# A change to a kernel

A Trainium2 kernel in raw Bass. Each change is traced through the code before it is run; then its result is given, and at the end why.

## The inputs

From the reference program:

~~~python
D_MODEL = 1024
BATCH = 1
SEQ = 1024
DEPTH = 1
RET_HEADS = 4
RET_HEAD_DIM = D_MODEL // 2 // RET_HEADS
RET_WIDTH = RET_HEADS * RET_HEAD_DIM
RET_CHUNK = 128
DN_HEADS = 4
DN_HEAD_DIM = D_MODEL // 2 // DN_HEADS
DN_WIDTH = DN_HEADS * DN_HEAD_DIM
DN_CHUNK = 64
CONV_WIDTH = 4
ROPE_THETA = 10000.0
N_GROUPS = 4
EXPERTS_PER_GROUP = 8
N_EXPERTS = N_GROUPS * EXPERTS_PER_GROUP
TOP_K = 2
D_EXPERT = D_MODEL // 2
N_MOD = 6
NORM_EPS = 1e-6
IN_COLS = 4 * RET_WIDTH + 4 * DN_WIDTH + 2 * DN_HEADS
GRID_W = 64
NA_HEAD_DIM = 64
NA_WIDTH = D_MODEL // 2
NA_HEADS = NA_WIDTH // NA_HEAD_DIM
NA_KH = 8
NA_KW = 16
GLA_HEADS = 4
GLA_VAL_WIDTH = D_MODEL - NA_WIDTH
GLA_DV = GLA_VAL_WIDTH // GLA_HEADS
GLA_DK = GLA_DV // 2
GLA_KEY_WIDTH = GLA_HEADS * GLA_DK
GLA_GATE_RANK = 16
GLA_GATE_NORM = 16.0
GLA_CHUNK = 64
D_MIX = NA_WIDTH + GLA_VAL_WIDTH
D_FF = 4 * D_MODEL
D_IN = sum(IN_SPLITS)
EPS = 1e-6
_drawn_inputs = setup_inputs
def setup_inputs(seed=0):
    out = dict(first_inputs(seed))
    for name, value in second_inputs(seed + 1).items():
        if name != "x":
            out[name + "_2"] = value
    return out
def setup_inputs(seed=0):
    import zlib
    import numpy as np
    out = dict(_drawn_inputs(seed))
    spreads = {}
    factors = {'dn_norm_w': 3.976,
     'norm2_w': 2.831,
     'b_group': 3.707,
     'b_expert': 5.624,
     'final_norm_w': 4.217,
     'ln_mix_g_2': 3.141,
     'na_rpb_2': 143.125,
     'gla_gate_bias_fwd_2': 4.309,
     'gla_gate_bias_bwd_2': 4.503,
     'gla_norm_g_2': 20.675,
     'ln_ff_g_2': 10.845,
     'ln_final_g_2': 21.625}
    for name, (base, spread) in spreads.items():
        noise = np.random.default_rng([zlib.crc32(name.encode()), seed]).standard_normal(out[name].shape)
        drawn = base * np.exp(spread * noise) if base else spread * noise
        out[name] = __import__('jax').numpy.asarray(drawn.astype(out[name].dtype))
    for name, factor in factors.items():
        out[name] = (out[name] * factor).astype(out[name].dtype)
    return out
~~~

## The kernel

This version passes the check below. Parts that the changes do not touch are left out, as marked.

~~~python
import itertools
import math
from collections import namedtuple
from contextlib import ExitStack
import numpy as np
import concourse.bass as bass
from concourse import mybir
F32 = mybir.dt.float32
I32 = mybir.dt.int32
U32 = mybir.dt.uint32
ALU = mybir.AluOpType
ACT = mybir.ActivationFunctionType
AX = mybir.AxisListType
ds = bass.ds
P = 128
T = 1024
D = 1024
NT = T // P
NK = D // P
# ... lines 20 to 25 left out
DC = 64
GROUPS, PER_GROUP = 4, 8
NE = GROUPS * PER_GROUP
DE = D // 2
FULLS = 2 * T // (P // 2 + 1)
BLOCKS = FULLS + NE // 2
ROWS, W = 16, 64
KH, KW = 8, 16
NAH, NAD = 8, 64
DK, DV = 64, 128
DFF = 4 * D
# ... lines 37 to 42 left out
KEPT = 6 * P + 2 + 8 + W
EARLY_AT, TABLES_AT, A_AT, N_AT, U_AT = 3584, 11136, 11904, 11904 + 32 * KB, 11904 + 64 * KB
def shape_constants():
# ... lines 46 to 54 left out
    c["behind"] = same & (j > i[None, :])
# ... lines 56 to 58 left out
    q = i % W
    start = np.clip(q - KW // 2, 0, W - KW)[:, None]
    k = np.arange(W)[None, :]
# ... lines 62 to 78 left out
        m.inc = (sem, step)
# ... lines 80 to 83 left out
    def up(self):
        self.made += 1
        return Mark(self.sem, self.made * self.step, self.step)
# ... lines 87 to 90 left out
class Program:
    def __init__(self, nc, ctx, io):
        self.nc, self.ctx, self.io, self.signals, self.named = nc, ctx, io, {}, {}
# ... lines 94 to 106 left out
    def on(self, names, loads="", gathers="", way=""):
        names, loads, gathers = names.split(), loads.split(), gathers.split()
        made = [self.flag(n + way) for n in names] + [self.flag(n + way, 16) for n in loads] + [self.flag(n + way, 16, new=True) for n in gathers]
        return namedtuple("Signals", names + loads + gathers)(*made)
    def retire(self, signals):
        for signal in signals:
            self.signals.pop(signal.name)
            if not signal.alone:
                self.spare[signal.step].append(signal)
    def area(self, name, shape, dtype=F32):
        self.named[name] = self.named.get(name, 0) + 1
        return self.nc.sbuf_tensor(f"{name}_{self.named[name]}", list(shape), dtype)
    def at(self, name, offset, *shape, dt=F32):
        self.named[name] = self.named.get(name, 0) + 1
        return self.nc.alloc_sbuf_tensor_at(f"{name}_{self.named[name]}", list(shape), dt, offset=MAP_BASE + offset)
    def meet(self, sync=True):
        nc = self.nc
        engines = (nc.tensor, nc.vector, nc.scalar, nc.gpsimd) + ((nc.sync,) if sync else ())
        for engine in engines:
            m = self.barrier.up()
            engine.drain().then_inc(*m.inc)
        for engine in engines:
            engine.wait_ge(*m)
class Areas:
    def __init__(self, k):
        self.k, self.ctx = k, ExitStack()
    def __enter__(self):
        return self
    def __call__(self, name, *shape, dt=F32):
        return self.ctx.enter_context(self.k.area(name, shape, dt))
    def __exit__(self, *failed):
        self.ctx.close()
def wide(ap, axis, n):
    shape = list(ap.shape)
    shape.insert(axis, n)
    return ap.unsqueeze(axis).broadcast_to(shape)
# ... lines 143 to 164 left out
def transposes(k, bank, src, n=4):
# ... lines 166 to 177 left out
def front_areas(k):
    f = front_at
    return Front(k.at("x_first", f(32), P, NT, D), [k.at(f"xn_first{n}", f(84 + 4 * n), P, D) for n in range(2)], k.at("x_scrap", f(92), P, D), k.at("ss_first", f(96), P, NT),
                 k.at("mod_acc", f(100), P, 6 * D), [k.at(f"wa{n}", f(124 + 8 * n), P, 2 * D) for n in range(RING)], k.at("cT", f(148), P, NK),
# ... lines 182 to 184 left out
def front(k, b, hT, affine, affine_rows, cols, gate2, ret_s, wz):
    s = k.on("acc_zero c_silu ada_step columns_made columns_out affine_ready squared eps_added rstd xn_ready turned_0 turned_1 half_0_out half_1_out projected "
             "rows_out_a rows_out_v angle_ready sine_made rest_made rest_out",
             "c_loaded pos_loaded ada_bias wa_0 wa_1 wa_2 x_got_0 x_got_1 x_got_2 x_got_3 w_0 w_1")
# ... lines 189 to 194 left out
    k.meet()
    k.retire(s)
def front_ada_load(k, s, b, q):
# ... lines 198 to 200 left out
    rows = k.io["w_ada"][q % NK * P:(q % NK + 1) * P, q // NK * 2 * D:(q // NK + 1) * 2 * D]
    k.nc.sync.dma_start(b.ring[n][:, :], rows).then_inc(*(s.wa_0, s.wa_1, s.wa_2)[n].up().inc)
def front_w_load(k, s, b, at):
    cols = k.io["w_in"][:, at * BANK:(at + 1) * BANK].rearrange("(k p) c -> p k c", p=P)
    k.nc.sync.dma_start(b.w[at % 2][:, :, :], cols).then_inc(*(s.w_0, s.w_1)[at % 2].up().inc)
def front_sync(k, s, b):
    sy, io = k.nc.sync, k.io
# ... lines 208 to 213 left out
    for n, got in enumerate((s.x_got_0, s.x_got_1, s.x_got_2, s.x_got_3)):
        rows = io["x"][2 * n * P:2 * (n + 1) * P, :].rearrange("(m p) c -> p m c", p=P)
        sy.dma_start(b.x[:, 2 * n:2 * (n + 1), :], rows).then_inc(*got.up().inc)
# ... lines 217 to 236 left out
def front_ada_vector(k, s, b, q):
# ... lines 238 to 243 left out
    part = b.acc[:, j * 2 * D:(j + 1) * 2 * D]
    v.scalar_tensor_tensor(part, b.ring[n][:, :], b.cT[:, q % NK:q % NK + 1], part, ALU.mult, ALU.add).then_inc(*s.ada_step.up().inc)
def front_vector(k, s, b, hT, affine, affine_rows, cols, gate2):
# ... lines 247 to 263 left out
    for at in range(4):
        for m in range(NT):
# ... lines 266 to 281 left out
            if at == 3 and m == 5:
                v.wait_ge(*s.rest_made(5))
                for n, dst in enumerate((b.gate1[0][:, :], b.gate1[1][:, :], gate2[:, 0:BANK], gate2[:, BANK:])):
                    v.tensor_copy(dst, k.bank[(5, 6, 7, 4)[n]][:, :]).then_inc(*V.up().inc)
# ... lines 286 to 293 left out
        src = k.bank[5 + 2 * (i % 2)][:, (f - 4) * P:(f - 3) * P]
# ... lines 295 to 299 left out
        src = k.bank[4 + 2 * (i % 2)][:, f * P:(f + 1) * P]
# ... lines 301 to 307 left out
def front_scalar(k, s, b, hT, affine):
# ... lines 309 to 314 left out
    for i in range(NT):
# ... lines 316 to 318 left out
        a.activation(b.scrap[:, :], b.x[:, i, :], ACT.Square, scale=D ** -0.5, accum_out=b.ss[:, i:i + 1]).then_inc(*s.squared.up().inc)
# ... lines 320 to 341 left out
def front_columns(k, b, bank, parts):
    for n, j in enumerate(parts):
        for f in range(NK):
            at = j * D + f * P
            t = k.nc.tensor.matmul(bank[:, n * NK + f:n * NK + f + 1], b.acc[:, at:at + P], k.c("ones")[:, 0:1], start=True, stop=True)
    return t
def front_tensor(k, s, b, hT):
# ... lines 349 to 354 left out
    for at in range(4):
        pe.wait_ge(*(s.w_0, s.w_1)[at % 2](at // 2 + 1))
# ... lines 357 to 370 left out
def front_rest(k, s, b, n):
    pe = k.nc.tensor
    if n == 0:
        pe.wait_ge(*s.ada_step(3 * NK))
        front_columns(k, b, k.bank[4], (3, 4))
        for j in range(2 * NK):
            at = (3 + j // NK) * D + j % NK
            t = pe.matmul(k.bank[4][:, 2 * NK + j:2 * NK + j + 1], b.acc[:, at:at + D - j % NK:NK], k.c("ones")[:, 0:1], start=True, stop=True)
# ... lines 379 to 381 left out
    for at, bank in (((2 * D, 5), (2 * D + BANK, 6), (5 * D, 7)), ((5 * D + BANK, 4),))[n]:
        pe.matmul(k.bank[bank][:, :], k.c("ones"), b.acc[:, at:at + BANK], start=True, stop=True).then_inc(*s.rest_made.up().inc)
def rotary_vector(k, s, b):
# ... lines 385 to 396 left out
    v.tensor_tensor(ang, wide(b.posf[:, :], 2, DH // 2), wide(k.c("inv_freq"), 1, NT), ALU.mult).then_inc(*V.up().inc)
# ... lines 398 to 404 left out
        src = ang
# ... lines 406 to 408 left out
            src = red
        v.wait_ge(*V.now())
        v.tensor_scalar(red, red, turn * two_pi, np.pi, ALU.add, ALU.min).then_inc(*V.up().inc)
        v.wait_ge(*V.now())
        v.tensor_scalar(red, red, -np.pi, None, ALU.max).then_inc(*s.angle_ready.up().inc)
Retention = namedtuple("Retention", "qk qkT t1 kw sT o ss state")
# ... lines 415 to 421 stand in the diff
def retention(k, s, f, hT, retT, z, wz, y_rows, rpb_rows, conv_s, conv_b):
    at = lambda name, kb, n: [k.at(f"r_{name}{j}", front_at(kb) + j * n * 4, P, n) for j in range(2)]
    b = Retention(at("qk", 68, 2 * BANK), at("qkT", 76, 2 * BANK), at("t1", 84, 2 * BANK), at("kw", 92, BANK), at("sT", 96, BANK), at("o", 100, BANK),
                  [k.at(f"r_ss{j}", front_at(158.5) + 32 * j, P, RH) for j in range(2)], k.at("r_state", front_at(104), P, BANK))
    zero = k.at("zero", front_at(158), P, P)
    retention_sync(k, s, zero, y_rows, rpb_rows, conv_s, conv_b)
    retention_vector(k, s, b, f)
    retention_gpsimd(k, s, b, f, zero)
# ... lines 430 to 447 stand in the diff
    for m in range(NT):
        if m >= 2:
            pe.wait_ge(*s.z_out(m - 1))
        for f in range(NK):
            t = pe.matmul(k.bank[6 + m % 2][:, :], hT[:, f, m * P:(m + 1) * P], wz[:, f, :], start=f == 0, stop=f == NK - 1)
            if f == NK - 1:
# ... lines 454 to 462 left out
def retention_rows(b, f, n, i):
# ... lines 464 to 466 left out
    return x[:, :, 0, :], x[:, :, 1, :], y, t4, wide(f.cos[:, i, :], 1, 2 * RH), wide(f.sin[:, i, :], 1, 2 * RH)
# ... lines 468 to 470 left out
def retention_vector_tile(k, s, b, f, n):
# ... lines 472 to 474 left out
    for i in range(n, NT, 2):
# ... lines 476 to 487 left out
        v.tensor_tensor(heads(b.kw[n][:, :]), heads(b.qk[n][:, BANK:]), wide(k.c("ret_key"), 2, DH), ALU.mult).then_inc(*s.key_ready.up().inc)
# ... lines 489 to 503 left out
        v.tensor_tensor(heads(b.o[n][:, :]), heads(bank[1][:, :]), wide(k.c("ret_out"), 2, DH), ALU.mult).then_inc(*s.o_taken.up().inc)
# ... lines 505 to 518 left out
def retention_gpsimd(k, s, b, f, zero):
    g = k.nc.gpsimd
    g.memset(zero[:, :], 0.0).then_inc(*s.zeroed.up().inc)
# ... lines 522 to 556 left out
        src = bank[2][:, :].rearrange("p (h t) -> p h t", h=RH)
# ... lines 558 to 598 left out
def channels_load(k, s, wbuf, w, col0, n):
    cols = w[:, col0 + n * P:col0 + (n + 1) * P].rearrange("(k p) c -> p k c", p=P)
    k.nc.sync.dma_start(wbuf[n % 2][:, :, :], cols).then_inc(*(s.w_0, s.w_1)[n % 2].up().inc)
def channels_tensor(k, s, wbuf, xT, n, evacuated):
    pe = k.nc.tensor
    pe.wait_ge(*(s.w_0, s.w_1)[n % 2](n // 2 + 1))
# ... lines 605 to 610 left out
CONV_SIGNALS = ("ab_made ab_out ab_turned ab_taken a_ready neg_rate soft_part g_ready g_sums gcum_ready tail_ready g_exp beta_ready "
# ... lines 612 to 614 left out
def delta_conv_areas(k):
    f = front_at
    return Conv([k.at(f"w_qkv{n}", f(124 + 4 * n), P, NK, P) for n in range(2)], k.at("conv_w", f(132), P, 12, 4),
                [k.at(f"conv_raw{n}", f(48 + 4.25 * n), P, T + 3) for n in range(2)], [k.at(f"conv_out{n}", f(57 + 4 * n), P, T) for n in range(2)],
                k.at("w_ab", f(132.25), P, NK, 2 * RH), k.at("abT", f(65), P, T), [k.at(f"conv_sq{h}", f(69 + 2 * h), P, 4, P) for h in range(2)],
                k.at("conv_ss", f(73), P, 2 * RH, NT), k.at("ab", f(73.25), P, NT, 2 * RH), k.at("alog", f(132.75), P, RH), k.at("dt_bias", f(132.75) + 32, P, RH),
# ... lines 621 to 627 stand in the diff
    channels_load(k, s, b.wbuf, io["w_in"], 4 * BANK, 0)
    sy.dma_start(b.cw[:, :, :], io["conv"]).then_inc(*s.taps_loaded.up().inc)
    sy.dma_start(b.alog[:, :], spread(io["a_log"], RH)).then_inc(*s.a_log_loaded.up().inc)
    sy.dma_start(b.dtb[:, :], spread(io["dt_bias"], RH)).then_inc(*s.dt_loaded.up().inc)
# ... lines 632 to 655 stand in the diff
    for p in range(PAIRS):
        b3 = b.bias[:, p, :].rearrange("p (r c) -> p r c", c=W)
        g.tensor_tensor(b3, b3, wide(k.c("window"), 1, 2 * KH - 1), ALU.add).then_inc(*s.bias_ready.up().inc)
Conv = namedtuple("Conv", "wbuf cw raw conv wab abT sq ss ab alog dtb dnw u0 u1 u2 bias")
def thin_side(h, rows):
    return slice(h * P // 2, h * P // 2 + rows)
def thin_projection(k, w, xT, rows, bank):
    for f in range(NK):
        for h in range(2):
            t = k.nc.tensor.matmul(k.bank[bank + h][thin_side(h, rows), :], w[:, f, :], xT[:, f, h * BANK:(h + 1) * BANK], start=f == 0, stop=f == NK - 1)
    return t
def delta_conv_tensor(k, s, b, hT, d):
    pe = k.nc.tensor
    pe.wait_ge(*s.w_ab_loaded(1))
# ... lines 670 to 689 left out
            for h, out in enumerate((s.half_0_out, s.half_1_out)):
                if j >= 2:
                    pe.wait_ge(*out(j - 1))
                transposes(k, k.bank[4 + 2 * (j % 2) + h], b.conv[j % 2][:, h * BANK:(h + 1) * BANK]).then_inc(*s.channels_turned.up().inc)
def delta_conv_half(k, dtok, j, h):
# ... lines 695 to 703 stand in the diff
        a.activation(b.abT[side, h * BANK:(h + 1) * BANK], k.bank[h][side, :], ACT.Copy).then_inc(*s.ab_out.up().inc)
    a.wait_ge(*s.ab_taken(2))
    a.activation(d.beta[:, :, :], b.ab[:, :, RH:], ACT.Sigmoid).then_inc(*s.beta_ready.up().inc)
    a.wait_ge(*s.a_log_loaded(1))
    a.activation(b.alog[:, :], b.alog[:, :], ACT.Exp).then_inc(*s.neg_rate.up().inc)
    a.wait_ge(*s.a_ready(1))
    u = b.u1[:, :, :]
    a.activation(u, b.u0[:, :, :], ACT.Abs).then_inc(*A.up().inc)
    a.wait_ge(*A.now())
    a.activation(u, u, ACT.Exp, scale=-1.0).then_inc(*A.up().inc)
    a.wait_ge(*A.now())
    a.activation(u, u, ACT.Ln, bias=1.0).then_inc(*s.soft_part.up().inc)
    a.wait_ge(*s.front_zero(2))
    for n in range(13):
        if n:
            j = n - 1
            a.wait_ge(*s.channels_turned(2 * j + 1))
            a.activation(*delta_conv_half(k, dtok, j, 0), ACT.Copy).then_inc(*s.half_0_out.up().inc)
            if j < 2 * RH:
                for h, out in enumerate((s.half_0_out, s.half_1_out)):
                    a.wait_ge(*out(j + 1))
                    if j:
                        a.wait_ge(*s.summed(2 * (j - 1) + h + 1))
                    a.activation(b.sq[h][:, :, :], dtok[:, 4 * h:4 * h + 4, j * P:(j + 1) * P], ACT.Square).then_inc(*s.squared.up().inc)
        if n == 1:
            a.wait_ge(*s.tail_ready(1))
            a.activation(d.etail[:, :, :], b.u2[:, :, :], ACT.Exp).then_inc(*s.g_exp.up().inc)
            a.activation(d.gtot[:, :, :], gate_sums(k, 1), ACT.Exp).then_inc(*s.g_exp.up().inc)
        if n < 12:
            a.wait_ge(*s.projected(n + 1))
            if n >= 2:
                a.wait_ge(*s.taps_made(n - 1))
            for h in range(2):
                raw = b.raw[n % 2][:, 3 + h * BANK:3 + (h + 1) * BANK]
                a.activation(raw, k.bank[2 * (n % 2) + h][:, :], ACT.Copy).then_inc(*s.raw_ready.up().inc)
            a.wait_ge(*s.taps_made(n + 1))
            a.activation(b.conv[n % 2][:, :], b.conv[n % 2][:, :], ACT.Silu).then_inc(*s.conv_ready.up().inc)
def delta_conv_vector(k, s, b, dtok, d):
# ... lines 742 to 749 left out
    v.wait_ge(*s.dt_loaded(1))
    u = b.u0[:, :, :]
    v.tensor_tensor(u, b.ab[:, :, 0:RH], wide(b.dtb[:, :], 1, NT), ALU.add).then_inc(*s.a_ready.up().inc)
# ... lines 753 to 758 left out
    v.scalar_tensor_tensor(d.gl[:, :, :], u, -1.0, wide(b.alog[:, :], 1, NT), ALU.mult, ALU.mult).then_inc(*s.g_ready.up().inc)
    v.wait_ge(*s.taps_loaded(1))
    v.wait_ge(*s.front_zero(2))
    for n in range(13):
        if n:
            j = n - 1
            v.wait_ge(*s.channels_turned(2 * n))
            v.tensor_copy(*delta_conv_half(k, dtok, j, 1)).then_inc(*s.half_1_out.up().inc)
# ... lines 767 to 786 left out
def delta_conv_gpsimd(k, s, b, dtok, z, d):
    g = k.nc.gpsimd
    g.wait_ge(*s.dn_norm_loaded(1))
    for i in range(NT):
        zi = heads(z[:, i, :])
        g.tensor_tensor(zi, zi, wide(b.dnw[:, :], 1, RH), ALU.mult).then_inc(*k.G.up().inc)
    for j in range(12):
        rows = dtok[:, :, j * P:(j + 1) * P]
        if j < 2 * RH:
# ... lines 796 to 804 left out
            g.tensor_tensor(rows, rows, wide(ss, 2, P), ALU.mult).then_inc(*k.G.up().inc)
            if j == 2:
                near_bias_gpsimd(k, s, b)
        else:
# ... lines 809 to 812 left out
            g.tensor_tensor(rows, rows, d.beta[:, :, h:h + 1].broadcast_to([P, NT, P]), ALU.mult).then_inc(*k.G.up().inc)
# ... lines 814 to 820 left out
def delta(k, hT, dtok, z, d, deltaT, res_s, res_b):
# ... lines 822 to 825 left out
    one = k.on("zeroed state_ready")
    s = [k.on(DELTA_SIGNALS, way=f"_{n}") for n in range(STREAMS)]
# ... lines 828 to 830 left out
    interleave(*(delta_vector(k, one, s[n], tiles[n], d, dtok, z, state, n) for n in streams))
    interleave(*(delta_scalar(k, s[n], tiles[n], deltaT, n) for n in streams))
    interleave(*(delta_gpsimd(k, s[n], tiles[n], d, dtok, n) for n in streams))
    interleave(*(delta_tensor(k, one, s[n], tiles[n], dtok, state, n) for n in streams))
    k.meet()
# ... lines 836 to 843 left out
def delta_vector(k, one, s, b, d, dtok, z, state, n):
# ... lines 845 to 848 left out
    for c in range(NT // STREAMS):
# ... lines 850 to 871 left out
        v.tensor_tensor(heads(b.dec), heads(b.B), wide(k.c("level1"), 1, RH), ALU.mult).then_inc(*m.inc)
        v.wait_ge(*m)
        mu = s.U_ready.up()
        v.scalar_tensor_tensor(heads(U), heads(b.dec), -1.0, wide(k.c("ident"), 1, RH), ALU.mult, ALU.add).then_inc(*mu.inc)
# ... lines 876 to 878 left out
        v.scalar_tensor_tensor(heads(X), heads(bank[0][:, :]), -1.0, wide(k.c("ident"), 1, RH), ALU.mult, ALU.add).then_inc(*mx.inc)
# ... lines 880 to 894 left out
        v.tensor_tensor(R, dtok[:, i, 2 * BANK:], bank[1][:, :], ALU.subtract).then_inc(*s.R_ready.up().inc)
# ... lines 896 to 945 left out
        src = bank[0][:, :].rearrange("p (h t) -> p h t", h=RH)
        a.activation(deltaT[:, :, i * P:(i + 1) * P], src, ACT.Copy).then_inc(*s.mix_out.up().inc)
        yield
def delta_gpsimd(k, s, b, d, dtok, n):
# ... lines 950 to 952 left out
    for c in range(NT // STREAMS):
        i = STREAMS * c + n
        krow = dtok[:, i, BANK:2 * BANK]
        if c:
            g.wait_ge(*s.applied(2 * c))
        g.tensor_tensor(heads(b.gb), wide(k.c("until"), 1, RH), wide(d.gl[:, i, :], 2, P), ALU.mult).then_inc(*s.spread.up().inc)
        g.tensor_tensor(heads(b.kb), heads(krow), wide(d.beta[:, i, :], 2, DH), ALU.mult).then_inc(*s.spread.up().inc)
        yield from pause(4)
        g.wait_ge(*s.exps(2 * (c + 1)))
        g.tensor_tensor(heads(b.dec), heads(b.dec), wide(k.c("until"), 1, RH), ALU.mult).then_inc(*s.scaled.up().inc)
# ... lines 963 to 965 left out
        g.tensor_tensor(heads(krow), heads(krow), wide(d.etail[:, i, :], 2, DH), ALU.mult).then_inc(*s.scaled.up().inc)
# ... lines 967 to 971 left out
        g.tensor_tensor(heads(BM[1]), heads(b.B), wide(k.c("level2"), 1, RH), ALU.mult).then_inc(*s.BM_next.up().inc)
        yield from pause(2)
        for level in range(1, TOP + 1):
            yield
            if level < TOP:
                g.wait_ge(*s.BX_made(TOP * c + level))
                g.tensor_tensor(heads(BM[(level + 1) % 2]), heads(b.B), wide(k.c(f"level{LEVELS[level + 1]}"), 1, RH), ALU.mult).then_inc(*s.BM_next.up().inc)
# ... lines 979 to 983 left out
def delta_tensor(k, one, s, b, dtok, state, n):
# ... lines 985 to 988 left out
    for c in range(NT // STREAMS):
        i = STREAMS * c + n
        row = dtok[:, i, :]
# ... lines 992 to 1064 left out
def residual_areas(k, gate1):
    f = front_at
    return Residual([k.at(f"w_mixed{h}", f(16 * h), P, NK, BANK) for h in range(2)], [k.at(f"x_mixed{m}", f(32 + 4 * m), P, D) for m in range(NT)],
                    [k.at(f"xn_mixed{n}", f(64 + 4 * n), P, D) for n in range(2)], [k.at(f"gated{n}", f(72 + 2 * n), P, BANK) for n in range(4)],
                    k.at("ss_mixed", f(80), P, NT), gate1)
def residual_signals(k):
    return k.on("out_made rows_gated x_added squared eps_added rstd xn_ready turned_0 turned_1 half_0_out half_1_out",
                "w_got_0 w_got_1 x_got_0 x_got_1 x_got_2 x_got_3 x_stored xn_stored_0 xn_stored_1", way="_res")
def residual_prefetch(k, s, b, delta_s):
    sy = k.nc.sync
# ... lines 1075 to 1078 left out
def residual(k, s, b, retT, deltaT, hT, affine, x_out, xn_out):
# ... lines 1080 to 1084 left out
    k.meet()
    k.retire(s)
def residual_sync(k, s, b, x_out, xn_out):
    sy = k.nc.sync
# ... lines 1089 to 1150 left out
def residual_scalar(k, s, b, hT, affine):
    a = k.nc.scalar
    for m in range(NT + 1):
        if m < NT:
# ... lines 1155 to 1159 left out
            a.activation(xn, x, ACT.Square, scale=D ** -0.5, accum_out=ss).then_inc(*s.squared.up().inc)
# ... lines 1161 to 1170 left out
def route(k, h2T, gates, where, tokens, experts):
    early, late = packed(k, "route", N_AT), packed(k, "route", N_AT + 144 * KB)
    b = Route(early("w", NK, NL), early("b", NL), early("logits", NT, NL), early("eq", NT, NE), early("gp", NT, 8), early("top", NT, 8), early("ix", NT, 8, dt=U32),
# ... lines 1174 to 1176 left out
              late("w2", NT, NE), late("row_of", NT, 2), late("blk_of", NT, 2), late("parts", 2, NT, 2, dt=U32), late("hp0", P), late("hp1", P), late("hb0", BLOCKS),
              late("hb1", BLOCKS), late("pos", NT, 2), early("lT", T), early("fresh", SAME - 1))
    s = k.on("columns_made columns_out logits_made group_shifted group_exp ratio_ready ratio_exp chosen_ready ranks_made places_ready places_read",
             "w_group_loaded w_expert_loaded b_group_loaded b_expert_loaded")
    sy, io = k.nc.sync, k.io
# ... lines 1182 to 1188 left out
    k.meet(sync=False)
# ... lines 1190 to 1199 left out
def route_tensor(k, s, b, h2T):
# ... lines 1201 to 1214 left out
    for n in range(NT):
        for j in range(2):
            pe.wait_ge(*s.places_ready(2 * n + j + 1))
            t = pe.matmul(k.bank[3][:, 0:BLOCKS], (b.hp0, b.hp1)[j][:, :], (b.hb0, b.hb1)[j][:, :], start=n + j == 0, stop=n + j == NT)
# ... lines 1219 to 1229 left out
def route_vector(k, s, b, gates, where, tokens, experts):
# ... lines 1231 to 1234 left out
        src = lg[:, :, GROUPS + n * PER_GROUP:GROUPS + (n + 1) * PER_GROUP]
# ... lines 1236 to 1253 left out
    v.tensor_tensor(ixf[:, :, 0:2], ixf[:, :, 0:2], wide(a2, 2, 2), ALU.add).then_inc(*V.up().inc)
# ... lines 1255 to 1262 left out
    for j in range(2):
        v.tensor_tensor(b.hot[:, j], wide(k.c("row")[:, 0:NE], 1, NT), ixf[:, :, j:j + 1].broadcast_to([P, NT, NE]), ALU.is_equal).then_inc(*V.up().inc)
# ... lines 1265 to 1273 left out
    for n in range(NT):
        for j in range(2):
# ... lines 1276 to 1279 left out
            v.tensor_scalar((b.hb0, b.hb1)[j][:, :], k.c("row")[:, 0:BLOCKS], b.blk_of[:, n, j:j + 1], k.c("token")[:, n:n + 1],
                            ALU.is_equal, ALU.mult).then_inc(*s.places_ready.up().inc)
    v.wait_ge(*s.places_read(2 * NT))
    v.tensor_copy(tokens[:, 0:BLOCKS], k.bank[3][:, 0:BLOCKS]).then_inc(*V.up().inc)
    v.memset(tokens[:, BLOCKS:], 0).then_inc(*V.up().inc)
    return known
def route_groups_vector(k, s, b):
# ... lines 1287 to 1291 left out
    for h in range(2):
        src = k.bank[6 * h][:, 4 * h * NL:4 * (h + 1) * NL].rearrange("p (m e) -> p m e", e=NL)
        v.tensor_tensor(lg[:, 4 * h:4 * h + 4, :], src, wide(b.br[:, :], 1, 4), ALU.add).then_inc(*V.up().inc)
# ... lines 1295 to 1308 left out
    v.tensor_tensor(b.eq[:, :, 0:GROUPS], wide(k.c("row")[:, 0:GROUPS], 1, NT), ixf[:, :, 0:1].broadcast_to([P, NT, GROUPS]), ALU.is_equal).then_inc(*V.up().inc)
def route_blocks_vector(k, s, b, experts):
    v, V = k.nc.vector, k.V
    rows, row = k.bank[2][:, 0:NE], k.c("row")
    v.wait_ge(*s.ranks_made(1))
    v.tensor_scalar(b.low[:, :], rows, -float(P // 2), None, ALU.add).then_inc(*V.up().inc)
# ... lines 1315 to 1317 left out
    v.tensor_tensor(b.cnt[:, :, :], b.low[:, :].unsqueeze(2).broadcast_to([P, NE, NT]), wide(k.c("steps"), 1, NE), ALU.is_gt).then_inc(*V.up().inc)
# ... lines 1319 to 1322 left out
    v.scalar_tensor_tensor(b.left[:, :], full, -float(P), rows, ALU.mult, ALU.add).then_inc(*V.up().inc)
# ... lines 1324 to 1328 left out
    for n, d in enumerate((1, 2, 4, 8, 16)):
        src, dst = ((b.upto0, b.upto1), (b.upto1, b.upto0))[n % 2]
        v.wait_ge(*V.now())
        v.tensor_tensor(dst[:, :, 16:], src[:, :, 16:], src[:, :, 16 - d:16 - d + NE], ALU.add).then_inc(*V.up().inc)
    total = dst[:, :, 16:]
    v.wait_ge(*V.now())
    v.tensor_tensor(b.first[:, :, :], total, b.first[:, :, :], ALU.subtract).then_inc(*V.up().inc)
    v.tensor_tensor(b.blk[:, 0:FULLS, :], wide(total[:, 0, :], 1, FULLS), row[:, 0:FULLS].unsqueeze(2).broadcast_to([P, FULLS, NE]), ALU.is_le).then_inc(*V.up().inc)
    v.tensor_tensor(b.blk[:, FULLS:, :], wide(total[:, 1, :], 1, NE), row[:, 0:NE].unsqueeze(2).broadcast_to([P, NE, NE]), ALU.is_le).then_inc(*V.up().inc)
# ... lines 1338 to 1355 left out
def route_places_vector(k, s, b, where):
# ... lines 1357 to 1360 left out
    v.tensor_tensor(place, ranks, wide(b.whole[:, :], 1, NT), ALU.is_lt).then_inc(*V.up().inc)
# ... lines 1362 to 1366 left out
    v.tensor_tensor(place, place, wide(in_full, 1, NT), ALU.mult).then_inc(*V.up().inc)
    v.wait_ge(*V.now())
    v.tensor_tensor(place, place, wide(in_half, 1, NT), ALU.add).then_inc(*V.up().inc)
# ... lines 1370 to 1385 left out
Experts = namedtuple("Experts", "w1 w3 w2 rows idx xsT act hid hidT y")
# ... lines 1387 to 1402 left out
def experts_pass(k, scale, shift, tokens, experts, known, xn, ys, indices, begin_next):
    n_at = lambda kb: N_AT + kb * KB
    sets = [[k.at(f"e_w{j}_{n}", n_at(48 * n + 16 * j), P, NK, DE) for j in range(2)] + [k.at(f"e_w2_{n}", n_at(48 * n + 32), P, DE // P, D)] for n in range(SETS)]
    b = Experts(*([w[j] for w in sets] for j in range(3)), [k.at(f"e_rows{n}", A_AT + 4 * n * KB, P, D) for n in range(ROWS_AHEAD)],
                k.at("e_idx", n_at(158), P, BLOCKS + 1, 8, dt=U32),
                [k.at(f"e_xsT{n}", n_at(144 + 4 * n), P, NK, P) for n in range(2)], k.at("e_act", n_at(152), P, DE), k.at("e_hid", n_at(154), P, DE),
                k.at("e_hidT", n_at(156), P, DE), [k.at(f"e_y{n}", A_AT + (24 + 4 * n) * KB, P, D) for n in range(2)])
    s = k.on("idx_ready up_made half_0_turned hid_turned half_1_turned down_made silu_ready hidT_out half_0_out y_out_a hid_ready half_1_out y_out_v",
# ... lines 1411 to 1417 left out
    k.nc.sync.wait_ge(*s.down_made(BLOCKS))
    k.nc.sync.wait_ge(*s.y_out_a(BLOCKS))
    k.nc.sync.wait_ge(*s.y_out_v(BLOCKS))
    begin_next()
    k.meet()
    for signal, step in ((s.half_0_turned, 1), (s.half_1_turned, 1), (s.half_0_out, 4), (s.half_1_out, 4)):
        signal.made = signal.base + step * (BLOCKS + 1)
    return s
def used_blocks(engine, experts):
    at = FULLS + NE
    return [engine.value_load(experts[0:1, at + n:at + n + 1], min_val=0, max_val=(NE, NE, 2 * NE)[n]) for n in range(3)]
def group_used(used, at):
    column, _, pair = UNITS[min(at, BLOCKS - 1)]
# ... lines 1431 to 1437 left out
    sy = k.nc.sync
# ... lines 1439 to 1444 left out
def experts_load_group(k, s, b, experts, used, at):
    sy = k.nc.sync
    if at >= BLOCKS:
        return
    with sy.If(group_used(used, at)):
        for u in range(at, min(at + 2, BLOCKS)):
# ... lines 1451 to 1460 left out
def experts_load(k, s, b, experts, used, u):
    sy, io = k.nc.sync, k.io
    up, gate, down = experts_loaded(s)
# ... lines 1464 to 1468 left out
    which = [sy.value_load(experts[0:1, table:table + 1], min_val=0, max_val=NE - 1) for table in tables]
    for load, e in zip(loads, which):
# ... lines 1471 to 1475 left out
        rows = lambda w: io[w][ds(e, 1)].squeeze(0).rearrange("(p k) f -> p k f", p=P)
        sy.dma_start(b.w1[n][:, :, :], rows("w1"), cond=there, bounds_check="skip_entire_dma").then_inc(*up[n].up().inc)
        sy.dma_start(b.w3[n][:, :, :], rows("w3"), cond=there, bounds_check="skip_entire_dma").then_inc(*gate[n].up().inc)
    for load, e in zip(loads, which):
# ... lines 1480 to 1483 left out
        rows = io["w2"][ds(e, 1)].squeeze(0).rearrange("(k p) f -> p k f", p=P)
        sy.dma_start(b.w2[n][:, :, :], rows, cond=there, bounds_check="skip_entire_dma").then_inc(*down[n].up().inc)
# ... lines 1486 to 1496 left out
def experts_gather(k, s, b, xn, at):
    g, n = k.nc.gpsimd, at % ROWS_AHEAD
    got, column = experts_rows_got(s)[n], UNITS[at][0] if at < BLOCKS else BLOCKS
# ... lines 1500 to 1502 left out
    g.indirect_dma_start(out=b.rows[n][:, :], out_offset=None, in_=xn[:, :],
                         in_offset=bass.IndirectOffsetOnAxis(ap=b.idx[:, column, 0:1], axis=0)).then_inc(*got.up().inc)
def experts_gather_group(k, s, b, xn, used, at):
    g = k.nc.gpsimd
    experts_gather(k, s, b, xn, at)
    if at == BLOCKS - 1:
        experts_gather(k, s, b, xn, BLOCKS)
        experts_gathers_done(k, s, BLOCKS + 1)
# ... lines 1511 to 1519 left out
def experts_turn(k, s, b, at, half):
    out = (s.half_0_turned, s.half_1_turned)[half]
    for q in range(4):
        f = half * 4 + q
        t = k.nc.tensor.transpose(k.bank[half][:, q * P:(q + 1) * P], b.rows[at % ROWS_AHEAD][:, f:f + D - NK + 1:NK], k.c("ident"))
# ... lines 1525 to 1528 left out
def experts_blocks(engine, used, work, skip, rest, at=0):
    if at == BLOCKS:
        return
    end = min(at + 2, BLOCKS)
    with engine.If(group_used(used, at)):
        for u in range(at, end):
            with engine.If(unit_used(used, UNITS[u])):
                work(u)
            with engine.Else():
                skip(u)
        experts_blocks(engine, used, work, skip, rest, end)
    with engine.Else():
        rest(at, BLOCKS - at)
# ... lines 1542 to 1550 left out
    (up, gate, down), got = experts_loaded(s), experts_rows_got(s)
# ... lines 1552 to 1614 left out
def experts_rows_out(k, s, b, n, half, scale, shift):
    for q in range(4):
        f = half * 4 + q
        dst, src = b.xsT[n][:, f, :], k.bank[half][:, q * P:(q + 1) * P]
        if half:
            k.nc.vector.tensor_scalar(dst, src, scale[:, f:f + 1], shift[:, f:f + 1], ALU.mult, ALU.add).then_inc(*s.half_1_out.up().inc)
        else:
            k.nc.scalar.activation(dst, src, ACT.Identity, scale=scale[:, f:f + 1], bias=shift[:, f:f + 1]).then_inc(*s.half_0_out.up().inc)
# ... lines 1623 to 1705 left out
def mix_areas(k, cols, gates, where, gate2):
    u = lambda kb: U_AT + int(kb * KB)
    return Mix([k.at(f"x_tile{n}", u(80 + 4 * n), P, D) for n in range(4)], [[k.at(f"y{n}_{j}", u(48 + 8 * n + 4 * j), P, D) for j in range(2)] for n in range(2)],
               [k.at(f"y_idx{n}", u(131.5) + 32 * n, P, 1, dt=U32) for n in range(2 * NT)],
               [k.at(f"x_normed{n}", u(72 + 4 * n), P, D) for n in range(2)], k.at("x_squares", u(64) + 128, P, 4 * NT), k.at("final_w", u(103), P, D),
# ... lines 1711 to 1713 left out
def mix_signals(k):
    return k.on("x_summed squared_1 rstd_1 x_normed squared_2 rstd_2 xn_ready turned_0 turned_1 half_0_out half_1_out projected r_out qk_out v_out idx_ready eps_added",
# ... lines 1716 to 1721 left out
    queue = k.nc.sync if i < 4 else k.nc.scalar
# ... lines 1723 to 1727 left out
def mix_prefetch(k, s, b, x_dram):
    mix_x_load(k, s, b, x_dram, 0)
    k.nc.sync.dma_start(b.norm_w[:, :], spread(k.io["final_norm_w"], D)).then_inc(*s.norm_got.up().inc)
# ... lines 1731 to 1825 left out
def mix_scalar_rows(k, s, b, x_dram, x_out, i):
# ... lines 1827 to 1834 left out
    a.activation(xn, x, ACT.Square, scale=D ** -0.5, accum_out=b.ss[:, 4 * i:4 * i + 1]).then_inc(*s.squared_1.up().inc)
# ... lines 1836 to 1838 left out
    a.activation(xn, x, ACT.Square, scale=D ** -0.5, accum_out=b.ss[:, 4 * i + 1:4 * i + 2]).then_inc(*s.squared_2.up().inc)
    a.wait_ge(*s.squared_2(i + 1))
    a.wait_ge(*s.rstd_2(i + 1))
    a.activation(xn, x, ACT.Copy, scale=b.ss[:, 4 * i + 1:4 * i + 2]).then_inc(*s.xn_ready.up().inc)
# ... lines 1843 to 1882 left out
def decay_prefetch(k, s, b):
    sy, io = k.nc.sync, k.io
# ... lines 1885 to 1887 left out
    for n, way in enumerate(("fwd", "bwd")):
        for h in range(2):
            sy.dma_start(b.gu[thin_side(h, 2 * RANK), n * KW2:(n + 1) * KW2][n * RANK:(n + 1) * RANK, :], io[f"gate_up_{way}"]).then_inc(*s.gates_got.up().inc)
        sy.dma_start(b.gbias[:, n * KW2:(n + 1) * KW2], spread(io[f"gate_bias_{way}"], KW2)).then_inc(*s.gates_got.up().inc)
# ... lines 1892 to 1931 left out
PAIRS = NAH // 2
# ... lines 1933 to 1973 left out
def near_loads(k, mix_s, d, wv, wqk, near, bias_rows):
    sy, io = k.nc.sync, k.io
# ... lines 1976 to 1985 left out
    sy.dma_start(near.bias[:, :, :], bias_rows).then_inc(*d.bias_got.up().inc)
    for lo, n, src in ((0, NT, near.val_even[W:P, 0:NT, :]), (W, NT - 1, near.val_even[0:W, 1:NT, :])):
        sy.dma_start(near.val_odd[lo:lo + W, 0:n, :], src).then_inc(*d.val_odd_got.up().inc)
# ... lines 1989 to 2007 left out
def near_units_scalar(k, d, near):
    a = k.nc.scalar
    for u in range(NT + 4 * PAIRS):
# ... lines 2011 to 2014 left out
        dst = near.val_even[:, m, :] if m is not None else near.qkT[:, c, h * BANK:(h + 1) * BANK]
        a.activation(dst, k.bank[6 + u % 2][:, :], ACT.Copy).then_inc(*d.unit_out.up().inc)
# ... lines 2017 to 2029 left out
def gla_vector(k, s, other, b, qkvr, oacc, n):
# ... lines 2031 to 2035 left out
    for r in range(NT):
# ... lines 2037 to 2053 left out
        for u in range(2):
            v.wait_ge(*s.scored(2 * r + u + 1))
            v.tensor_tensor(two_heads(b.AT[:, :], u), heads(bank[1 + u][:, 0:2 * P]), wide(k.c(mask), 1, 2), ALU.mult).then_inc(*s.AT_ready.up().inc)
# ... lines 2057 to 2142 left out
def gla_tensor(k, s, b, qkvr, la, n):
# ... lines 2144 to 2149 left out
    for r in range(NT):
# ... lines 2151 to 2181 left out
        for p in range(2):
            cols = slice(p * 2 * DV, (p + 1) * 2 * DV)
            for q in range(2):
                rows = slice(q * DC, (q + 1) * DC)
# ... lines 2186 to 2191 left out
        for j, q in enumerate(gla_halves(n)):
            rows = slice(q * DC, (q + 1) * DC)
# ... lines 2194 to 2211 left out
def neighbourhood(k, d, b):
    k.nc.vector.wait_ge(*d.bias_got(1))
# ... lines 2214 to 2225 left out
def near_scalar(k, s, b, n):
    a, q2, sc, st = k.nc.scalar, b.q2[n], b.sc[n], b.st[n]
    yield from pause(n)
    for u, i, p in near_rows(n):
# ... lines 2230 to 2232 left out
        a.activation(q2[0:W, 0:W], b.qkT[0:W, p, at], ACT.Copy, scale=NAD ** -0.5).then_inc(*k.A.up().inc)
        a.activation(q2[W:P, W:P], b.qkT[W:P, p, at], ACT.Copy, scale=NAD ** -0.5).then_inc(*s.q_ready.up().inc)
# ... lines 2235 to 2239 left out
        a.activation(b.qkT[0:W, p, at], k.bank[n][0:W, 0:W], ACT.Copy).then_inc(*k.A.up().inc)
        a.activation(b.qkT[W:P, p, at], k.bank[n][W:P, W:P], ACT.Copy).then_inc(*s.mix_out.up().inc)
def near_vector(k, s, b, n):
    v, V, sc, st = k.nc.vector, k.V, b.sc[n], b.st[n]
    yield from pause(n)
    for u, i, p in near_rows(n):
# ... lines 2246 to 2251 left out
        v.tensor_tensor(sc[:, :], k.bank[n][:, :], b.bias[:, p, dr * W:(dr + KH) * W], ALU.add).then_inc(*m.inc)
# ... lines 2253 to 2272 left out
def near_tensor(k, s, d, b, n):
    pe, bank = k.nc.tensor, k.bank[n]
    yield from pause(n)
    for u, i, p in near_rows(n):
# ... lines 2277 to 2282 left out
        pe.matmul(bank[:, :], b.q2[n][:, :], b.qkT[:, PAIRS + p, lo * W:(lo + KH) * W], start=True, stop=True).then_inc(*s.scored.up().inc)
# ... lines 2284 to 2305 left out
def out_prefetch(k, s, b):
    for h, got in enumerate((s.w_got_0, s.w_got_1)):
        rows = k.io["w_out_2"][:, h * BANK:(h + 1) * BANK].rearrange("(k p) c -> p k c", p=P)
        k.nc.sync.dma_start(b.w[h][:, :, :], rows).then_inc(*got.up().inc)
# ... lines 2310 to 2312 left out
    sy = k.nc.sync
# ... lines 2314 to 2361 left out
def out_scalar(k, s, b):
    a = k.nc.scalar
    for m in range(NT + 1):
        if m < NT:
# ... lines 2366 to 2369 left out
            a.activation(xn, x, ACT.Square, scale=D ** -0.5, accum_out=ss).then_inc(*s.squared.up().inc)
# ... lines 2371 to 2407 left out
    sy, (q, down) = k.nc.sync, divmod(ph, 2)
# ... lines 2409 to 2415 left out
        src = k.io["w_ff2"][q * D + kh * BANK:q * D + (kh + 1) * BANK, nh * BANK:(nh + 1) * BANK]
    else:
        src = k.io["w_ff1"][kh * BANK:(kh + 1) * BANK, q * D + nh * BANK:q * D + (nh + 1) * BANK]
    got = (s.w_got_0, s.w_got_1, s.w_got_2, s.w_got_3)[role]
    sy.dma_start(mlp_blocks(b, ph)[role][:, :, :], src.rearrange("(k p) c -> p k c", p=P)).then_inc(*got.up().inc)
def mlp(k, s, b, out_s, out_b, out):
    k.nc.sync.dma_start(b.norm_w[:, :], spread(k.io["ln_final_g_2"], D)).then_inc(*s.norm_got.up().inc)
# ... lines 2423 to 2483 left out
def mlp_scalar(k, s, b, x, out):
# ... lines 2485 to 2495 left out
    for at in range(NT):
# ... lines 2497 to 2499 left out
        a.activation(b.sq[:, :], x[at][:, :], ACT.Square, scale=D ** -0.5, accum_out=b.ss[:, at:at + 1]).then_inc(*s.squared.up().inc)
# ... lines 2501 to 2539 left out
def mlp_up_vector(k, s, b, q, step, col, th):
    v, ph = k.nc.vector, 2 * q
    for g in range(4):
        dst, src = b.uT[:, col + g, th * BANK:(th + 1) * BANK], k.bank[4 * ((ph + step) % 2) + g][:, :]
        v.wait_ge(*mlp_made(s, ph, step, g))
        if step == 6:
            v.wait_ge(*s.relu_ready(4 * q + g + 1))
            m = s.added.up()
            v.tensor_tensor(dst, dst, src, ALU.mult).then_inc(*m.inc)
# ... lines 2549 to 2552 left out
        v.tensor_tensor(dst, dst, src, ALU.add).then_inc(*m.inc)
        v.wait_ge(*m)
        v.scalar_tensor_tensor(dst, dst, 0.0, dst, ALU.max, ALU.mult).then_inc(*s.u_ready.up().inc)
def mlp_down_vector(k, s, x, ph, step, rows, cols, g):
    v = k.nc.vector
    dst = x[4 * rows + g][:, cols * BANK:(cols + 1) * BANK]
    v.wait_ge(*mlp_made(s, ph, step, g))
    v.tensor_tensor(dst, dst, k.bank[4 * ((ph + step) % 2) + g][:, :], ALU.add).then_inc(*s.added.up().inc)
# ... lines 2561 to 2577 left out
        for step, rows, cols in ((0, 0, 0), (1, 0, 0), (2, 0, 1), (3, 1, 1), (4, 1, 1), (5, 0, 1), (6, 1, 0)):
# ... lines 2579 to 2598 left out
def build(nc, io, out):
    with ExitStack() as ctx:
# ... lines 2601 to 2608 left out
        dram = lambda name, *shape: nc.dram_tensor(name, list(shape), F32, kind="Internal").ap()
        xn_rows, y_rows = dram("xn_rows", T, D), dram("y_rows", BLOCKS * P, D)
        x_rows = [dram(f"x_rows{n}", T, D) for n in range(2)]
        rpb_rows, bias_rows = dram("rpb_rows", NAH, 2 * KH - 1, W, 2 * W - 1), dram("bias_rows", P, PAIRS, (2 * KH - 1) * W)
# ... lines 2613 to 2622 left out
        dtok, d, res_b = k.at("dtok", front_at(0), P, NT, 3 * BANK), delta_gates(k), residual_areas(k, b.gate1)
        ret_s, wz = retention_signals(k), k.at("w_z", front_at(124), P, NK, BANK)
        front(k, b, hT, affine, affine_rows, cols, gate2, ret_s, wz)
        conv_s = delta_conv_signals(k)
# ... lines 2627 to 2651 left out
def arrays_of(inputs):
# ... lines 2653 to 2655 left out
    io = {n: a[n][0] for n in ("x", "w_ada", "w_in", "w_out", "w_group", "w_expert", "w1", "w3", "w2",
                               "w_in_2", "w_out_2", "w_ff1_2", "w_ff2_2")}
# ... lines 2658 to 2663 left out
    for n, src in (("a_log", "a_log"), ("dt_bias", "dt_bias"), ("dn_norm_w", "dn_norm_w"), ("b_group", "b_group"),
                   ("b_expert", "b_expert"), ("final_norm_w", "final_norm_w"), ("ln_final_g_2", "ln_final_g_2"),
                   ("gla_norm_g", "gla_norm_g_2"), ("gate_bias_fwd", "gla_gate_bias_fwd_2"), ("gate_bias_bwd", "gla_gate_bias_bwd_2")):
        io[n] = vec(src)
    io["gate_up_fwd"], io["gate_up_bwd"] = a["gla_gate_up_fwd_2"][0], a["gla_gate_up_bwd_2"][0]
    rpb = np.zeros((NAH, 2 * KH - 1, 2 * W - 1), np.float32)
# ... lines 2670 to 2678 left out
    io = {n: nc.dram_tensor(f"in_{n}", a.shape, mybir.dt.from_np(a.dtype), kind="ExternalInput").ap() for n, a in arrays.items()}
# ... lines 2680 to 2683 left out
~~~

## The check

Each version is built for the chip and then run in the instruction-level simulator with its race detector on. The run must end, and the outputs must be finite and agree with the reference within bounds. A version can fail by a data race, a semaphore race, a deadlock, NaN or inf, wrong values, a read of memory that it has not written, or a refusal by the build. The simulator fills memory that was never written with NaN and refuses most reads of bytes that still belong to an earlier tile.

## Change 1, to the kernel above

~~~diff
--- before.py
+++ after.py
@@ -415,7 +415,7 @@
 RET = ("turned_even turned_odd key_ready qk_turned qT_out kT_out scored masked_ready inner_made state_ready o_taken o_squared o_summed eps_added o_root o_ready "
        "o_turned mix_out gate_ready zeroed z_made z_out")
 def retention_signals(k):
-    return k.on(RET, "wz_loaded rpb_spread y_cleared", way="_ret")
+    return k.on(RET, "wz_loaded", way="_ret")
 def retention_prefetch(k, front_s, s, wz):
     k.nc.sync.wait_ge(*front_s.ada_step(3 * NK))
     k.nc.sync.dma_start(wz[:, :, :], k.io["w_in"][:, 7 * BANK:8 * BANK].rearrange("(k p) c -> p k c", p=P)).then_inc(*s.wz_loaded.up().inc)
@@ -430,18 +430,16 @@
     two = range(2)
     weave(rounds(*(retention_scalar(k, s, b, f, retT, n) for n in two)), z_units_scalar(k, s, z), 2.0)
     weave(rounds(*(retention_tensor_tile(k, s, b, f.qkvg, n) for n in two)), z_units_tensor(k, s, hT, wz), 2.0)
-    k.meet()
+    k.meet(sync=False)
     k.retire(s)
 def retention_sync(k, s, zero, y_rows, rpb_rows, conv_s, conv_b):
     sy = k.nc.sync
-    sy.dma_start(rpb_rows, wide(k.io["rpb"], 2, W)).then_inc(*s.rpb_spread.up().inc)
+    sy.dma_start(rpb_rows, wide(k.io["rpb"], 2, W)).then_inc(*conv_s.rpb_spread.up().inc)
     sy.wait_ge(*s.zeroed(2))
     rows = y_rows.rearrange("(p b) (r c) -> p (b r) c", p=P, c=P)
-    sy.dma_start(rows, wide(zero[:, :], 1, BLOCKS * D // P)).then_inc(*s.y_cleared.up().inc)
+    sy.dma_start(rows, wide(zero[:, :], 1, BLOCKS * D // P)).then_inc(*conv_s.y_cleared.up().inc)
     sy.wait_ge(*s.z_made(NT))
     delta_conv_prefetch(k, conv_s, conv_b)
-    sy.wait_ge(*s.rpb_spread(1))
-    sy.wait_ge(*s.y_cleared(1))
 def z_units_tensor(k, s, hT, wz):
     pe = k.nc.tensor
     pe.wait_ge(*s.wz_loaded(1))
@@ -621,7 +619,7 @@
                 k.at("dn_norm_w", f(133), P, DH), *(k.at(f"gates_u{n}", f(73.5 + 0.125 * n), P, NT, RH) for n in range(3)),
                 k.at("near_bias", f(76), P, PAIRS, (2 * KH - 1) * W))
 def delta_conv_signals(k):
-    return k.on(CONV_SIGNALS, "w_0 w_1 w_ab_loaded taps_loaded a_log_loaded dt_loaded dn_norm_loaded bias_got bias_stored", way="_conv")
+    return k.on(CONV_SIGNALS, "w_0 w_1 w_ab_loaded taps_loaded a_log_loaded dt_loaded dn_norm_loaded bias_got bias_stored rpb_spread y_cleared", way="_conv")
 def delta_conv_prefetch(k, s, b):
     sy, io = k.nc.sync, k.io
     sy.dma_start(b.wab[:, :, :], io["w_in"][:, 8 * BANK:8 * BANK + 2 * RH].rearrange("(k p) c -> p k c", p=P)).then_inc(*s.w_ab_loaded.up().inc)
@@ -632,24 +630,27 @@
     sy.dma_start(b.dnw[:, :], spread(io["dn_norm_w"], DH)).then_inc(*s.dn_norm_loaded.up().inc)
     channels_load(k, s, b.wbuf, io["w_in"], 4 * BANK, 1)
 def delta_conv(k, s, b, hT, dtok, z, d, rpb_rows, bias_rows):
+    k.nc.sync.wait_ge(*s.rpb_spread(1))
+    near_bias_sync(k, s, b, rpb_rows)
     for n in range(2, 12):
         k.nc.sync.wait_ge(*s.projected(n - 1))
         channels_load(k, s, b.wbuf, k.io["w_in"], 4 * BANK, n)
     k.nc.sync.wait_ge(*s.bias_ready(PAIRS))
     k.nc.sync.dma_start(bias_rows, b.bias[:, :, :]).then_inc(*s.bias_stored.up().inc)
     k.nc.sync.wait_ge(*s.bias_stored(1))
+    k.nc.sync.wait_ge(*s.y_cleared(1))
     delta_conv_tensor(k, s, b, hT, d)
-    delta_conv_scalar(k, s, b, dtok, d, rpb_rows)
+    delta_conv_scalar(k, s, b, dtok, d)
     delta_conv_vector(k, s, b, dtok, d)
     delta_conv_gpsimd(k, s, b, dtok, z, d)
     k.meet()
     k.retire(s)
-def near_bias_scalar(k, s, b, rpb_rows):
+def near_bias_sync(k, s, b, rpb_rows):
     RW = 2 * W - 1
     for h in range(NAH):
         src = bass.AP(rpb_rows.tensor, rpb_rows.offset + h * (2 * KH - 1) * W * RW + W - 1, [[RW - 1, W], [W * RW, 2 * KH - 1], [1, W]])
         dst = b.bias[(h % 2) * W:(h % 2 + 1) * W, h // 2, :].rearrange("p (r c) -> p r c", c=W)
-        k.nc.scalar.dma_start(dst, src).then_inc(*s.bias_got.up().inc)
+        k.nc.sync.dma_start(dst, src).then_inc(*s.bias_got.up().inc)
 def near_bias_gpsimd(k, s, b):
     g = k.nc.gpsimd
     g.wait_ge(*s.bias_got(NAH))
@@ -695,9 +696,8 @@
     return dtok[:, 4 * h:4 * h + 4, j * P:(j + 1) * P], k.bank[4 + 2 * (j % 2) + h][:, :].rearrange("p (m d) -> p m d", d=P)
 def gate_sums(k, n):
     return k.bank[7][:, n * 32:n * 32 + 32].rearrange("p (m h) -> p m h", h=RH)
-def delta_conv_scalar(k, s, b, dtok, d, rpb_rows):
+def delta_conv_scalar(k, s, b, dtok, d):
     a, A = k.nc.scalar, k.A
-    near_bias_scalar(k, s, b, rpb_rows)
     for h in range(2):
         side = thin_side(h, 2 * RH)
         a.wait_ge(*s.ab_made(1))
~~~

### Trace

1. The diff, hunk by hunk.
- Hunk 1: `rpb_spread` and `y_cleared` leave the `_ret` signals.
- Hunk 2: `retention` ends in `k.meet(sync=False)`. The two DRAM DMAs in `retention_sync` increment `conv_s.rpb_spread` and `conv_s.y_cleared`, and the two trailing sync waits go.
- Hunk 3: both names join the `_conv` signals as load flags with step 16.
- Hunk 4: `delta_conv` begins on sync with `wait_ge(rpb_spread(1))` and then `near_bias_sync`. A `y_cleared(1)` wait is added after `bias_stored(1)`. The eight bias loads move from the scalar queue to the sync queue.
- Hunk 5: `delta_conv_scalar` loses `rpb_rows` and the call.

2. Names and flags. `conv_s = delta_conv_signals(k)` stands in `build` just after `front(...)`, and `retention` already takes `conv_s`, so both flags exist before the DMAs that increment them. Each is incremented once, by 16, and waited for at count 1. Each has its own semaphore, so no other DMA fills the count, and the full 16 is what the Trainium skill, in the DMA page, asks for before data counts as landed. These two waits are sound.

3. Does the four-engine meet break the barrier count? `meet` calls `self.barrier.up()` once per listed engine, and each listed engine waits for the last mark. With `sync=False`, four increments are made and four engines wait for the fourth. Sync neither increments nor waits. In the next full `k.meet()` there are five more increments, and sync reaches its own after its `delta_conv` stream. The sum is consistent, and nobody waits for a missing increment.

4. Can `k.retire(s)` recycle a retention semaphore that sync still waits on? Sync waits on `s.zeroed(2)` and `s.z_made(NT)`. The conv signals were made before the retire. The full meet ending `delta_conv` includes sync, so phases begun after it find sync past those waits. No printed line allocates in between, although part of `build` is left out. Nothing is shown to fail here.

5. Deadlock on sync? Its order is now: rpb DMA, `zeroed(2)`, y DMA, `z_made(8)`, conv prefetch, `rpb_spread(1)`, eight bias DMAs, `projected(1)` and load 2, and so on to `projected(10)` and load 11, `bias_ready(4)`, the bias store, `bias_stored(1)`, `y_cleared(1)`, meet. `bias_ready` comes from gpsimd after `bias_got(8)`, whose eight DMAs precede it on sync. `projected(1)` needs prefetched weights, also earlier. There is no cycle.

6. DRAM ordering. The bias loads read `rpb_rows` with offset `h*15*64*127 + 63` and steps `[126, 64], [8128, 15], [1, 64]`. The greatest offset inside a head is 63 + 63*126 + 14*8128 + 63 = 121856, below 15*64*127 = 121920. These are the indices of the old code. The producer is the rpb DMA, closed by `wait_ge(*s.rpb_spread(1))` on the issuing engine. The destination keeps partitions in dim 0. A plain load is legal on sync.

7. The SBUF destination of those loads. `near_bias` is `k.at("near_bias", f(76), P, PAIRS, (2*KH-1)*W)`, with PAIRS = 4 and 15*64 = 960 columns. That is 3840 floats, 15360 bytes, or 15 KiB per partition, starting at `front_at(76)`. Who else lives there? In `retention`, `at("qkT", 76, 2*BANK)` makes two tiles of `2*BANK` floats, spaced `n*4` bytes apart. BANK is 512, as one 2 KiB PSUM bank implies, so each is 4 KiB: `qkT0` starts at `front_at(76)` and `qkT1` is 4096 bytes further. `at("t1", 84, 2*BANK)` follows with 8 KiB more. The body of `front_at` is left out, but `qkT0` and the bias get the same argument, 76, hence the same address. Bias bytes 0 to 8191 are therefore exactly `qkT0` and `qkT1`.

8. What orders the bias DMAs after the last access to `qkT`? Formerly they were on the scalar queue after the full `k.meet()`, whose drains cover tensor, vector, scalar and gpsimd. Now sync is outside that meet, so the ordering must come from sync's own waits:
- `zeroed(2)` comes from memsets at the start of retention.
- `z_made(8)` comes from the last z projection matmul on tensor.
- `rpb_spread(1)` comes from a DRAM-to-DRAM DMA that depends on no engine.
- `projected(1)` stands after `near_bias_sync`, so it protects nothing here.

9. Does `z_made(8)` imply that retention is done? `z_units_tensor` loops m = 0..7. For m = 0 and 1 it has no z_out wait. For m = 4 it waits for `z_out(3)`, and for m = 7 for `z_out(6)`. Its operands are `hT` and `wz`, its banks 6 and 7. It is woven into the tensor stream with the two `retention_tensor_tile` generators, which handle tiles 0, 2, 4, 6 and 1, 3, 5, 7. The bodies of `weave` and the retention tensor tile are left out, so the exact place of z unit 7 is unknown.

10. Could z unit 7 happen to be issued last on tensor? Even then its completion would cover the tensor matmuls, and any scalar or vector writes to `qkT` they had consumed. It would not cover the vector, gpsimd and scalar work of the last tiles that is not awaited by tensor. Any such access to `t1` (bias bytes 8192 to 15359) would need its own order. The weave exists to interleave z work with retention work, and nothing printed requires tile 7's transposes or scores before z unit 7. With z done earlier, later tiles still write `qkT0` and `qkT1` through `qT_out` and `kT_out`, and tensor reads them for `scored`. No chain to sync exists.

11. Was `z_made(8)` enough for the old prefetch? That one writes `w_qkv` at f(124) to f(132), `conv_w` at 132, `w_ab` at 132.25 and the small vectors up to about 133.5. `w_z` is 8*512*4 = 16 KiB from 124, so it spans 124 to 140. Everything prefetched lies over `w_z`, whose last reader is z unit 7. The wait fits that region but is not shown to cover the last accesses to 76 to 91.

12. Timing. The rpb DMA is issued before `zeroed` and moves 8*15*64*127*4 bytes, about 3.9 MB. It has much of retention in which to land, so `rpb_spread(1)` is no practical guard. The 24.6 MB y clear runs on beside it, but sync does not wait for it before the bias loads.

13. The late `y_cleared(1)` wait. The `zero` tile at `front_at(158)` is now read during `delta_conv`. The printed conv areas end below 134, so none overlaps it. The places of the `delta_gates` tiles are left out. The wait stands before sync's part of the closing meet, so later users of `y_rows` are ordered.

14. Weighing. Semaphore counts, queue order and DRAM dependencies hold. The removed sync participation leaves the bias DMAs that write the bytes of `r_qkT0` and `r_qkT1` with no wait on the last retention users of those bytes. The forecast is a race between the bias load and retention's accesses at `front_at(76)`. Corrupted queries or keys, or a damaged bias table, could follow from it, but the race is met first.

Verdict before the run: it fails with a data race (chance of passing: 4 in 100).

### Result

The version failed with a data race.

~~~text
RaceCondition: Single-core race (core 0)
WRITE(near_bias_1_116) without proper synchronization with prior op READ(r_qkT0_1_1017) which is PE instruction #630, but this WRITE is only synchronized with PE instructions through #620. The current op is SDMA packets on HWDGE queue of SP (qSPDynamicHW) engines 0,1,2,3,4,5,6,7,8,9,10,11,12,13,14,15 (#48 on engine 0).
Prior Instruction I-1754 :  PE Matmult out=[dt.float32@bank1_set:[[512, 128], [1, 128]]] in=[dt.float32@r_state_1_1029_set:[[512, 128], [1, 128]], dt.float32@r_qkT0_1_1017_set:[[1024, 128], [1, 128]]] start_tensor_calc=False stop_tensor_calc=True tile_size=(128, 128) tile_position=(0, 0) 
Current Instruction I-1799 :  SP DMACopy wait:S[x_got_3_57]>=32 out=[dt.float32@near_bias_1_116_set:[[3840, 64], [64, 15], [1, 64]]] in=[dt.float32@rpb_rows_set+63:[[126, 64], [8128, 15], [1, 64]]] queue=qSPDynamicHW mode=Copy oob_is_err=True cce_op=AluOpType.bypass single_packet=False ant_dge_precooked=False  update:S[x_got_1_55]+=16
~~~

## Trying a fix

Step 8 found this fault: the `near_bias_1_116` write on the SP queue has no order after retention's read of `r_qkT0_1_1017`, PE instruction #630; its synchronization reaches only PE #620. Sync must wait for all four engines' drains, without making those engines wait for sync.

~~~diff
--- before.py
+++ after.py
@@ -128,4 +128,5 @@
         for engine in engines:
             engine.wait_ge(*m)
+        return m
 class Areas:
     def __init__(self, k):
@@ -431,5 +432,5 @@
     weave(rounds(*(retention_scalar(k, s, b, f, retT, n) for n in two)), z_units_scalar(k, s, z), 2.0)
     weave(rounds(*(retention_tensor_tile(k, s, b, f.qkvg, n) for n in two)), z_units_tensor(k, s, hT, wz), 2.0)
-    k.meet(sync=False)
+    k.nc.sync.wait_ge(*k.meet(sync=False))
     k.retire(s)
 def retention_sync(k, s, zero, y_rows, rpb_rows, conv_s, conv_b):
~~~

The new wait follows the prefetch on sync and precedes every bias load. It counts the four drains, so accesses to `qkT` and `t1` are over. Increments of the next meet follow the counted ones through the engines' own waits, and no cycle arises, since the drains need nothing later from sync. The remaining risk is the y clear, which may still read `zero` while `delta_conv` writes a tile whose place is left out. Chance of passing: 85 in 100.

The patched version passed the check.

The patched version passes, which bears out the missing order; it was not run on a chip. The patch cures the fault and keeps the four engines free of sync, but gives up any overlap of the bias loads with retention's tail. "Sync must wait for all four engines' drains" is too strong: waits that cover the last users of those bytes would also do. The forecast's left-out tile place stayed open; the check reported no conflict there.

## Why change 1 failed

The deciding rule is that a write to overlapping bytes must be ordered after every earlier read and write of them; the message names a read. The overlap comes from the code and the missing order from the message. Before the change, the loads stood on the scalar queue behind a full `k.meet()`. The Trainium skill's architecture page treats engines as independent, so a chip could also overwrite `r_qkT0` before the matmul reads it. How often that would happen was not measured.

The trace in hindsight. Steps 7 to 10 decided it and hold: the shared `front_at(76)`, then sync's waits, which on PE reach no further than the last z matmul and what stands before it in the queue. Steps 9 and 10 left the weave order open, since its body is left out; the result settles that a retention matmul lay beyond what sync had awaited. Step 12's claim about when the rpb DMA lands was an estimate, and is not run. The second overlap named, part of `r_t1`, was not reported.

To carry over. When a queue is taken out of a barrier or DMAs are moved onto it, compare the bytes that each DMA touches with those of the previous phase, and check that the order that remains covers every conflicting read and write there, not merely those of another region.
